# Hybrid attention layer followed by a routed mixture of 32 experts

A Trainium2 kernel in raw Bass, and a series of changes to it. Each change is traced through the code, then its result is given.

The kernel runs three kinds of attention over 256 tokens, projects and normalises the result, and routes each token to four of 32 experts. Each engine has its own instruction stream, and hand-placed semaphores order them. The experts run in 16 pairs: the sync engine streams gate-up weights in four chunks into `gu_slot[par]` and down weights into the single `dn_slot`, the tensor engine gathers, multiplies and combines, and the scalar and vector engines move PSUM results and apply the activation. An expert with more than 64 tokens runs up to three extra blocks, counted in `nx`, and the tensor engine adds one to `xcomb` at the end of each. Before the sync engine overwrites a weight slot it waits on `guc` or `dn_used` for the main pass and on `xcomb` for the extra blocks.

## The inputs

The reference program's inputs, by name, type and shape:

~~~text
x: float32 [1, 256, 1024]
w_in: float32 [1, 1024, 2844]
b_in: float32 [1, 2844]
cmp_pos_k: float32 [1, 32, 64]
cmp_pos_v: float32 [1, 32, 64]
cmp_w1_k: float32 [1, 2048, 128]
cmp_w2_k: float32 [1, 128, 64]
cmp_w1_v: float32 [1, 2048, 128]
cmp_w2_v: float32 [1, 128, 64]
g_out: float32 [1, 1024]
w_out: float32 [1, 1024, 1024]
ln1_g: float32 [1, 1024]
ln1_b: float32 [1, 1024]
router_w: float32 [1, 1024, 32]
router_b: float32 [1, 32]
w_gate_up: float32 [1, 32, 1024, 2048]
b_gate_up: float32 [1, 32, 2048]
w_down: float32 [1, 32, 1024, 1024]
b_down: float32 [1, 32, 1024]
ln2_g: float32 [1, 1024]
ln2_b: float32 [1, 1024]
~~~

## The kernel

This version passes the check below. Parts that the changes do not touch are left out, as marked.

~~~python
from contextlib import ExitStack
import concourse.bass as bass
from concourse import mybir
ALU = mybir.AluOpType
ACT = mybir.ActivationFunctionType
AX = mybir.AxisListType
F32 = mybir.dt.float32
U32 = mybir.dt.uint32
I32 = mybir.dt.int32
P = 128
TOKENS = 256
TB = TOKENS // P
D = 1024
KT = D // P
DH = 64
CMP_LEN, CMP_STRIDE, CMP_BLOCKS = 32, 16, 16
N_EXPERTS = 32
TOP_K = 4
PAIRS = N_EXPERTS // 2
SLOTS = 64
EXPERTS_PADDED = N_EXPERTS + 2
GU_CHUNKS = 4
DN_CHUNKS = 4
ALPHA = 2.0 ** 0.25
SCALE = DH ** -0.5
LN_EPS, RMS_EPS = 1e-5, 1e-6
LIMIT, SWIGLU_ALPHA = 7.0, 1.702
MASKED = -1e30
NOT_ROUTED = -4096.0
GELU_C = 0.7978845608028654
C_Q, C_KC, C_VC, C_KS, C_VS, C_KW, C_VW, C_GATE = 0, 512, 640, 768, 896, 1024, 1152, 1280
C_FQ, C_FK, C_FV, C_FF, C_BQ, C_BK, C_BV, D_IN = 1304, 1560, 1816, 2072, 2076, 2332, 2588, 2844
V_SEL, V_WIN, V_GATE, V_FOX, V_F, V_SB, V_COLS = 0, 128, 256, 280, 536, 540, 796
def slope(head):
    return 2.0 ** (-8.0 * (head + 1) / 8)
def hybrid_layer(nc, x, w_in, b_in, pos_k, pos_v, w1_k, w2_k, w1_v, w2_v, g_out, w_out, ln1_g, ln1_b,
                 router_w, router_b, w_gu, b_gu, w_dn, b_dn, ln2_g, ln2_b, out):
    with ExitStack() as ctx:
        def sb(name, cols, dt=F32):
            return ctx.enter_context(nc.sbuf_tensor(name, [P, cols], dt))
        def sem(name):
            return ctx.enter_context(nc.semaphore(name))
        GU = KT * 2 * D
        WB = sb("WB", 2 * GU + KT * D)
        reg_b, reg_a, reg_dn = WB[:, 0:GU], WB[:, GU:2 * GU], WB[:, 2 * GU:2 * GU + KT * D]
        gu_slot = [reg_a.rearrange("p (k n) -> p k n", k=KT), reg_b.rearrange("p (k n) -> p k n", k=KT)]
        dn_slot = reg_dn.rearrange("p (k n) -> p k n", k=KT)
        w_in_sb = WB[:, GU:GU + KT * D_IN].rearrange("p (k n) -> p k n", k=KT)
        wo_sb = dn_slot
        def carver(region):
            at = [0]
            def take(cols, **shape):
                a = region[:, at[0]:at[0] + cols]
                at[0] += cols
                if shape:
                    names = " ".join(shape)
                    a = a.rearrange(f"p ({names}) -> p {names}", **shape)
                return a
            return take
        X = sb("X", TB * D)
        x_sb = X[:, :].rearrange("p (b d) -> p b d", b=TB)
# ... lines 62 to 89 left out
        CT = take(TB * P, b=TB, t=P)
# ... lines 91 to 95 left out
        K = sb("K", 1170)
# ... lines 97 to 128 left out
        V = take(TB * V_COLS, b=TB, c=V_COLS)
# ... lines 130 to 140 left out
        L = [take(768) for _ in range(3)]
        PT = [take(768) for _ in range(2)]
# ... lines 143 to 154 left out
        VCZ = take(512, h=8, d=DH)
# ... lines 156 to 179 left out
        PB = [ctx.enter_context(nc.psum_tensor(f"PB{i}", [P, 512], F32)) for i in range(8)]
# ... lines 181 to 212 left out
        NU = len(units)
        o_order = [("nsa", r) for r in range(4)] + [("fox", 0), ("fox", 1), ("sb", 0), ("sb", 1)]
        o_index = {k: i for i, k in enumerate(o_order)}
        def need(eng, what):
            n, v = ready[what]
            eng.wait_ge(s[n], v)
        def chain(eng, name):
            n = [0]
            def link(ins):
                n[0] += 1
                ins.then_inc(s[name], 1)
                eng.wait_ge(s[name], n[0])
            return link
        SMALLS = [0]
        @block.sync
        def _(sp_):
# ... lines 229 to 239 left out
            sp.dma_start(wo_sb[:, 4:8, :], w_out[0, 512:1024, :].rearrange("(r p) n -> p r n", p=P)).then_inc(s["wo_ld"], 16)
            sp.wait_ge(s["pv"], NU + 2)
            sp.wait_ge(s["ssqm"], 6)
            sp.wait_ge(s["oscaled"], 8)
            sp.wait_ge(s["rms_in"], 1)
            for t, src in ((lng, ln1_g), (lnb, ln1_b)):
                sp.dma_start(t, src[0:1, :].broadcast_to([P, D])).then_inc(s["ln_ld"], 16)
            sp.dma_start(rw, router_w[0].rearrange("(k p) e -> p k e", p=P)).then_inc(s["ln_ld"], 16)
            gu_v = w_gu[0].rearrange("e (k p) n -> e p k n", p=P)
            dn_v = w_dn[0].rearrange("e (k p) n -> e p k n", p=P)
            def load_gu(i, par, c):
                kk = KT // GU_CHUNKS
                src = gu_v[2 * i + par] if isinstance(i, int) else gu_v[bass.ds(2 * i + par, 1)].rearrange("e p k n -> (e p) k n")
                sp.dma_start(gu_slot[par][:, kk * c:kk * c + kk, :], src[:, kk * c:kk * c + kk, :]).then_inc(s_gul[par][c], 16)
            def load_dn(i, par, c):
                kk = KT // DN_CHUNKS
                src = dn_v[2 * i + par] if isinstance(i, int) else dn_v[bass.ds(2 * i + par, 1)].rearrange("e p k n -> (e p) k n")
                sp.dma_start(dn_slot[:, kk * c:kk * c + kk, :], src[:, kk * c:kk * c + kk, :]).then_inc(s_dnl[par][c], 16)
            def count_extra_blocks(e):
                n = sp.value_load(nx[0:1, e:e + 1] if isinstance(e, int) else nx[0:1, bass.ds(e, 1)], min_val=0, max_val=3)
                sp.reg_add(xcount, xcount, n)
            def extra_blocks_over():
                sp.wait_ge(s["xcomb"], sp.snap(xcount, min_val=1, max_val=97))
            xcount = sp.alloc_register("sp_extra_blocks")
            sp.reg_mov(xcount, 1)
            for par in range(2):
                for c in range(GU_CHUNKS):
                    load_gu(0, par, c)
            sp.wait_ge(s["op"], 12)
            for c in range(DN_CHUNKS):
                load_dn(0, 0, c)
            sp.dma_start(bgu[0:N_EXPERTS, :], b_gu[0]).then_inc(s["bgu_ld"], 16)
            sp.wait_ge(s["ysz"], 1)
            sp.dma_start(ysb[0:N_EXPERTS, :, :], b_dn[0].rearrange("e (h d) -> e h d", h=2)).then_inc(s["bdn_ld"], 16)
            sp.wait_ge(s["routed"], 1)
            count_extra_blocks(0)
            extra_blocks_over()
            for c in range(DN_CHUNKS):
                sp.wait_ge(s["dn_used"], c + 1)
                load_dn(0, 1, c)
            with sp.Fori(1, PAIRS) as i:
                for par in range(2):
                    extra_blocks_over()
                    for c in range(GU_CHUNKS):
                        sp.wait_ge(s["guc"], i * (2 * GU_CHUNKS) + (par * GU_CHUNKS + c + 1 - 2 * GU_CHUNKS))
                        load_gu(i, par, c)
                    count_extra_blocks(2 * i + par - 1)
                    extra_blocks_over()
                    for c in range(DN_CHUNKS):
                        sp.wait_ge(s["dn_used"], i * (2 * DN_CHUNKS) + (par * DN_CHUNKS + c + 1 - DN_CHUNKS))
                        load_dn(i, par, c)
            sp.wait_ge(s["guc"], N_EXPERTS * GU_CHUNKS)
            for t, src in ((fg, ln2_g), (fb, ln2_b)):
                sp.dma_start(t, src[0:1, :].broadcast_to([P, D])).then_inc(s["ln2_ld"], 16)
            for b in range(TB):
                sp.wait_ge(s["fout"], b + 1)
                sp.dma_start(out[0, P * b:P * b + P, :], yf[:, b, :]).then_inc(s["outd"], 16)
            sp.wait_ge(s["outd"], 16 * TB)
        @block.gpsimd
        def _(pool):
            link = chain(pool, "p_self")
            sel_op = pool.affine_select
            link(pool.memset(ident, 0.0))
            sel_op(out=ident, in_=ident, compare_op=ALU.not_equal, fill=1.0, base=0, pattern=[[-1, P]],
                   channel_multiplier=1).then_inc(s["cst"], 1)
            link(pool.memset(causal, 0.0))
            link(sel_op(out=causal[:, 0:P], in_=causal[:, 0:P], compare_op=ALU.is_ge, fill=MASKED, base=0,
                        pattern=[[-1, P]], channel_multiplier=1))
            sel_op(out=causal[:, P:384], in_=causal[:, P:384], compare_op=ALU.is_ge, fill=MASKED, base=P,
                   pattern=[[-1, 256]], channel_multiplier=1).then_inc(s["tables"], 1)
            pool.iota(dist[:, 0:P], [[1, P]], base=0, channel_multiplier=-1,
                      allow_small_or_imprecise_dtypes=True).then_inc(s["tables"], 1)
            pool.iota(dist[:, P:384], [[1, 256]], base=-P, channel_multiplier=-1,
                      allow_small_or_imprecise_dtypes=True).then_inc(s["tables"], 1)
            for t in (kzs, kzw, fkz, bqz, kv2[0], kv2[1]):
                pool.memset(t, 0.0).then_inc(s["zer"], 1)
# ... lines 316 to 321 left out
            pool.iota(iota_s, [[1, SLOTS]], base=0, channel_multiplier=0,
                      allow_small_or_imprecise_dtypes=True).then_inc(s["tables"], 1)
            pool.iota(pidx, [[0, SLOTS]], base=0, channel_multiplier=1,
                      allow_small_or_imprecise_dtypes=True).then_inc(s["tables"], 1)
            link(pool.memset(avail, 1.0))
            sel_op(out=avail[:, 0:1], in_=avail[:, 0:1], compare_op=ALU.is_ge, fill=0.0, base=-(CMP_LEN - 1),
# ... lines 328 to 334 left out
            pool.iota(dc, [[-P, TB], [CMP_STRIDE, 16]], base=CMP_LEN - 1, channel_multiplier=-1,
                      allow_small_or_imprecise_dtypes=True).then_inc(s["masks"], 1)
            link(pool.memset(vmask, 1.0))
            link(sel_op(out=vmask, in_=vmask, compare_op=ALU.is_ge, fill=0.0, base=0, pattern=[[-16, 8]],
# ... lines 339 to 367 left out
        def _(act):
            link = chain(act, "a_self")
            def small(dst, src):
                SMALLS[0] += 16
                act.dma_start(dst, src).then_inc(s["smalls"], 16)
            col = lambda v: v.rearrange("(p a) -> p a", a=1)
            with nc.allow_non_contiguous_dma(reason="vectors laid over partitions"):
                for name in ("kc", "vc", "ks", "kw", "fq0", "fq1", "fk0", "fk1", "bq0", "bq1", "bk0", "bk1"):
                    c = fdict[name][1]
                    small(bT[:, bcol[name]:bcol[name] + 1], col(b_in[0, c:c + P]))
                for g in range(2):
                    for r in range(4):
                        h = 4 * g + r
                        small(bT[64 * g:64 * g + 64, bcol[f"q{r}"]:bcol[f"q{r}"] + 1], col(b_in[0, DH * h:DH * h + DH]))
                        small(gT[64 * g:64 * g + 64, r:r + 1], col(g_out[0, DH * h:DH * h + DH]))
                for k in range(4, 8):
                    small(gT[:, k:k + 1], col(g_out[0, P * k:P * k + P]))
            for name, (c, n, at, _) in toks.items():
                small(bV[:, at:at + n], b_in[0:1, c:c + n].broadcast_to([P, n]))
            small(posr[0:16, :], pos_k[0].rearrange("(j a) d -> j (a d)", a=2))
            small(posr[16:32, :], pos_v[0].rearrange("(j a) d -> j (a d)", a=2))
            small(w2sb[:, 0:DH], w2_k[0])
            small(w2sb[:, DH:2 * DH], w2_v[0])
            small(rb, router_b[0:1, :].broadcast_to([P, N_EXPERTS]))
            for b in (1, 3):
                act.wait_ge(s["xt_ps"], b + 1)
                act.activation(xT[:, 2 * b:2 * b + 2, :].rearrange("p k t -> p (k t)"), PB[b][:, :], ACT.Copy)\
                   .then_inc(s["xt_sb"], 1)
            act.wait_ge(s["smalls"], SMALLS[0])
            act.wait_ge(s["zer"], 6)
            def bias_copy(dst, src, name, p0, p1):
                return act.activation(dst, src, ACT.Identity, bias=bT[p0:p1, bcol[name]:bcol[name] + 1])
            for n, name in enumerate(outputs):
                if name not in by_act:
                    continue
                act.wait_ge(s["proj"], n + 1)
                ps = PB[n % 8]
                if name in ("kc", "vc"):
                    d = kv2[0 if name == "kc" else 1]
                    bias_copy(d[0:64, 0, 0:256], ps[0:64, 0:256], name, 0, 64)
                    bias_copy(d[64:128, 1, 0:255], ps[64:128, 1:256], name, 64, 128)
                    bias_copy(d[64:128, 0, 0:255], ps[0:64, 1:256], name, 0, 64)
                    bias_copy(d[0:64, 1, 0:256], ps[64:128, 0:256], name, 64, 128).then_inc(s["ev_act"], 1)
                elif name in ("bk0", "bk1"):
                    bias_copy(bk[:, int(name[-1]), :], ps[:, 0:256], name, 0, 128).then_inc(s["ev_act"], 1)
                else:
                    d = {"ks": kzs, "kw": kzw, "fk0": fkz[:, 0], "fk1": fkz[:, 1]}[name]
                    bias_copy(d[0:64, 0, :], ps[0:64, 0:256], name, 0, 64)
# ... lines 416 to 427 left out
            def exps(u):
                act.wait_ge(s["ttr"], u + 1)
                l = L[u % 3]
                for c, (a, b) in enumerate(((0, 128), (128, 256), (256, 512), (512, 768))):
                    ins = act.activation(l[:, a:b], l[:, a:b], ACT.Exp, bias=nmx[u % 3][:, c:c + 1],
                                         accum_out=sm[u % 3][:, c:c + 1])
                ins.then_inc(s["exp"], 1)
            def pta(u):
                act.wait_ge(s["pts"], 2 * u + 1)
                if u >= 2:
                    act.wait_ge(s["pv"], u - 1)
                act.activation(PT[u % 2][:, 0:384], PB[4][:, 0:384], ACT.Copy).then_inc(s["pta"], 1)
            def squares(i):
                kind, r = o_order[i]
                last = {"nsa": 2 * r + 2, "fox": 9 + r, "sb": NU + 1 + r}[kind]
                act.wait_ge(s["pv"], last)
                ps = PB[6 + i % 2][:, 0:256]
                g = {"nsa": 0, "fox": 1, "sb": 2}[kind]
                first = r == 0
                if not first:
                    act.wait_ge(s["ssq_acc"], sum(1 for k, rr_ in o_order[:i] if rr_ > 0))
                link(act.activation(ssq[:, g, :] if first else sq, ps, ACT.Square))
                act.activation(oT[:, i, :], ps, ACT.Copy, scale=gT[:, i:i + 1]).then_inc(s["oscaled"], 1)
# ... lines 451 to 486 left out
            def slots_to_sbuf(h, n):
                act.wait_ge(s["ga"], n)
                act.activation(xg[:, 4 * h:4 * h + 4, :].rearrange("p k s -> p (k s)"), PB[6 + h][:, :], ACT.Copy)\
                   .then_inc(s["xg_ok"], 1)
# ... lines 491 to 494 left out
            with act.Fori(0, PAIRS) as i:
                for e in range(2):
# ... lines 497 to 512 left out
                    act.activation(ysb[64 * e:64 * e + 64, 0, :], PB[7][0:64, :], ACT.Copy)
                    act.activation(ysb[64 * e:64 * e + 64, 1, :], PB[7][64:128, :], ACT.Copy).then_inc(s["ysb_ok"], 1)
                    n = act.value_load(nx[0:1, bass.ds(2 * i + e, 1)], min_val=0, max_val=3)
                    with act.If(n > 0):
                        with act.Fori(0, n):
                            act.reg_add(xcount, xcount, 1)
                            xc = act.snap(xcount, min_val=1, max_val=96)
                            act.wait_ge(s["xga"], xc)
                            act.activation(xgx[:, :, :].rearrange("p k s -> p (k s)"), PB[6][:, :], ACT.Copy)\
                               .then_inc(s["xxg"], 1)
                            act.wait_ge(s["xct"], xc)
                            act.activation(CTx[:, :, :].rearrange("p b t -> p (b t)"), PB[7][:, 0:256], ACT.Copy)\
                               .then_inc(s["xctd"], 1)
                            act.wait_ge(s["xgok"], xc)
                            act.activation(sg, gt, ACT.Sigmoid, scale=SWIGLU_ALPHA).then_inc(s["xsig"], 1)
                            act.wait_ge(s["xat"], xc)
                            act.activation(actT[:, :, :].rearrange("p c s -> p (c s)"), PB[6][:, :], ACT.Copy)\
                               .then_inc(s["xactT"], 1)
                            act.wait_ge(s["xy"], xc)
                            act.activation(yx, PB[7][:, :], ACT.Copy).then_inc(s["xyd"], 1)
                    act.nop()
        @block.tensor
        def _(pe):
            mm_, tr = pe.matmul, pe.transpose
            def mm(o, l, r, start, stop):
                return mm_(o, l, r, start=start, stop=stop, skip_group_check=True)
# ... lines 539 to 546 left out
            pe.wait_ge(s["smalls"], SMALLS[0])
            tr(PB[7][:, 0:32], posr[0:32, :], ident[0:32, 0:32]).then_inc(s["posload"], 1)
            pe.wait_ge(s["xt_sb"], 4)
            for n, name in enumerate(outputs):
# ... lines 551 to 587 left out
            mm(PB[1][:, 4:8], le_ones[:, P:256], lf[:, 0, :], False, False)
            mm(PB[1][:, 4:8], le_ones[:, 0:P], lf[:, 1, :], False, True).then_inc(s["clq"], 1)
            for h in range(4):
                ps = PB[2 + h // 2][:, 256 * (h % 2):256 * (h % 2) + 256]
# ... lines 592 to 599 left out
            mm(PB[5][64:128, 0:32], w2sb[:, 0:DH], hidT[:, 0:32], True, True)
            mm(PB[6][:, 0:DH], hidV, w2sb[:, DH:2 * DH], True, True).then_inc(s["kcv"], 1)
            pe.wait_ge(s["kcv_sb"], 1)
            for b in range(TB):
# ... lines 604 to 611 left out
            def scores(u):
                kind, r = units[u]
                q, kz = {"sel": (qn, kzs), "win": (qn, kzw), "fox": (fq, fkz[:, r] if kind == "fox" else None)}[kind]
                if u >= 2:
                    pe.wait_ge(s["ttr"], u - 1)
                else:
                    pe.wait_ge(s["fb_ok"], 1)
                b0, b1 = PB[2 * (u % 2)], PB[2 * (u % 2) + 1]
                mm(b0[:, 0:256], q[:, r, 0:P], kz[:, :, 0:P], True, True)
                mm(b1[:, :], q[:, r, P:256], kz[:, :, :], True, True).then_inc(s["sc"], 1)
            def transposes(u):
                pe.wait_ge(s["scaled"], u + 1)
                l = L[u % 3]
                for h in range(2):
                    if u >= 1:
                        pe.wait_ge(s["pta" if h == 0 else "ptb"], u)
                    elif h == 0:
                        pe.wait_ge(s["pct_sb"], 1)
                    tr(PB[4 + h][:, 0:P], l[:, P * h:P * h + P], ident)
                    tr(PB[4 + h][:, P:256], l[:, 256 + 256 * h:384 + 256 * h], ident)
                    tr(PB[4 + h][:, 256:384], l[:, 384 + 256 * h:512 + 256 * h], ident).then_inc(s["pts"], 1)
# ... lines 633 to 656 left out
            for j in range(2):
                pe.wait_ge(s["ttr"], NU)
                mm(PB[2 * j][:, 0:256], bk[:, j, P:256], bqz[:, j, :, P:256], True, True)
                mm(PB[2 * j + 1][:, :], bk[:, j, 0:P], bqz[:, j, :, :], True, True).then_inc(s["zs"], 1)
            for j in range(2):
                pe.wait_ge(s["spm"], j + 1)
                v0 = PB[2 * j + 1][:, :].rearrange("p (h t) -> p h t", h=2)
                mm(PB[2 * j + 1][:, :], neg_ge, sp[j][:, 0:512], True, False)
                mm(v0[:, :, P:256], le_ones[:, P:256], sp[j][:, 512:768], False, True)
                mm(PB[2 * j][:, 0:256], neg_ge, sp[j][:, 512:768], True, True).then_inc(s["incl"], 1)
            for j in range(2):
                i = 6 + j
# ... lines 669 to 677 left out
            for g in range(3):
                for b in range(TB):
                    mm(PB[0][:, 2 * g + b:2 * g + b + 1], ssq[:, g, P * b:P * b + P], ones1, g == 0 and b == 0,
                       True).then_inc(s["ssqm"], 1)
            pe.wait_ge(s["wo_ld"], 48)
            pe.wait_ge(s["oscaled"], 8)
# ... lines 684 to 704 left out
                pe.wait_ge(s["x1tsb"], 2 * b + 2)
                for k in range(KT):
                    ins = mm(PB[b][:, 0:N_EXPERTS], x1T[:, k, P * b:P * b + P], rw[:, k, :], k == 0, k == KT - 1)
                ins.then_inc(s["lgt"], 1)
            pe.wait_ge(s["route"], 2)
            mm(PB[2][:, 0:32], before[:, 0:P], msk[:, 0, :], True, False)
            mm(PB[2][:, 32:64], before[:, P:256], msk[:, 0, :], False, False)
            mm(PB[2][:, 32:64], before[:, 0:P], msk[:, 1, :], False, False)
            mm(PB[2][:, 64:96], before[:, P:256], msk[:, 0, :], False, False)
            mm(PB[2][:, 64:96], before[:, P:256], msk[:, 1, :], False, True).then_inc(s["cntp"], 1)
            pe.wait_ge(s["routed"], 2)
            for b in range(TB):
                ins = tr(PB[4][0:N_EXPERTS, P * b:P * b + P], lg[:, b, :], ident)
            ins.then_inc(s["wt_ps"], 1)
            pe.wait_ge(s["wt_sb"], 1)
            pe.wait_ge(s["bdn_ld"], 16)
            acc = lambda b, h: PB[2 * b + h]
            for b in range(TB):
                if b == 1:
                    ins.then_inc(s["xcomb"], 1)
                for h in range(2):
                    ins = mm(acc(b, h)[:, :], CT[0:N_EXPERTS, b, :], ysb[0:N_EXPERTS, h, :], True, False)
            ins.then_inc(s["accinit"], 1)
            def gather(h):
                for k in range(4):
                    for b in range(TB):
                        ins = mm(PB[6 + h][:, P * k:P * k + P], x_sb[:, b, P * (4 * h + k):P * (4 * h + k) + P],
                                 oh[:, b, :], k == 0 and b == 0, b == TB - 1)
                ins.then_inc(s["ga"], 1)
            def combine():
                for b in range(TB):
                    for h in range(2):
                        ins = mm(acc(b, h)[:, :], CT[:, b, :], ysb[:, h, :], False, False)
                ins.then_inc(s["comb"], 1)
            def gate_up(e, xs, w, chunk_waits):
                for c in range(GU_CHUNKS):
                    chunk_waits(c)
                    if c == 0:
                        for n in range(4):
                            mm(PB[4 + n // 2][64 * (n % 2):64 * (n % 2) + 64, :], sel[:, e, :],
                               bgu[:, 512 * n:512 * n + 512], True, False)
                    for k in range(2 * c, 2 * c + 2):
                        for n in range(4):
                            ins = mm(PB[4 + n // 2][64 * (n % 2):64 * (n % 2) + 64, :], xs(k),
                                     w[:, k, 512 * n:512 * n + 512], False, k == KT - 1)
                    yield ins
            def down(chunk_waits):
                for c in range(DN_CHUNKS):
                    chunk_waits(c)
                    for k in range(2 * c, 2 * c + 2):
                        for h in range(2):
                            ins = mm(PB[7][64 * h:64 * h + 64, :], actT[:, k % 4, 64 * (k // 4):64 * (k // 4) + 64],
                                     dn_slot[:, k, 512 * h:512 * h + 512], k == 0, k == KT - 1)
                    yield ins
            def act_transposes():
                for c in range(4):
                    ins = tr(PB[6][:, P * c:P * c + P], act_sb[:, P * c:P * c + P], ident)
                return ins
            pe.wait_ge(s["ohs"], 1)
            gather(0)
# ... lines 765 to 768 left out
            with pe.Fori(0, PAIRS) as i:
                for e in range(2):
# ... lines 771 to 773 left out
                    def gu_waits(c, e=e):
                        pe.wait_ge(s_gul[e][c], 16 * i + 16)
                    for ins in gate_up(e, lambda k, e=e: xg[:, k, 64 * e:64 * e + 64], gu_slot[e], gu_waits):
                        ins.then_inc(s["guc"], 1)
                    if e == 0:
                        pe.wait_ge(s["ysb_ok"], 2 * i + 1)
                        combine()
                        tr(PB[6][:, 0:P], ohw[:, 0, :], ident)
                        tr(PB[6][:, P:256], ohw[:, 1, :], ident).then_inc(s["ct"], 1)
                        pe.wait_ge(s["ct_sb"], i + 1)
                    else:
                        pe.wait_ge(s["ohs"], i + 2)
                        pe.wait_ge(s["ysb_ok"], 2 * i + 2)
                        gather(0)
                        gather(1)
# ... lines 789 to 793 left out
                    def dn_waits(c, e=e):
                        pe.wait_ge(s_dnl[e][c], 16 * i + 16)
# ... lines 796 to 798 left out
                    with pe.If(n > 0):
                        with pe.Fori(0, n):
                            pe.reg_add(xcount, xcount, 1)
                            xc = pe.snap(xcount, min_val=1, max_val=96)
                            pe.wait_ge(s["xoh"], xc)
                            pe.wait_ge(s["ysb_ok"], E1 + 1)
                            for k in range(KT):
                                for b in range(TB):
# ... lines 807 to 811 left out
                            ins.then_inc(s["xct"], 1)
                            pe.wait_ge(s["xxg"], xc)
                            for ins in gate_up(e, lambda k: xgx[:, k, :], gu_slot[e], lambda c: None):
                                pass
                            ins.then_inc(s["xgu"], 1)
                            pe.wait_ge(s["xact"], xc)
                            act_transposes().then_inc(s["xat"], 1)
                            pe.wait_ge(s["xactT"], xc)
                            pe.wait_ge(s["xctd"], xc)
                            for ins in down(lambda c: None):
                                pass
                            ins.then_inc(s["xy"], 1)
                            pe.wait_ge(s["xyd"], xc)
                            for b in range(TB):
                                for h in range(2):
                                    ins = mm(acc(b, h)[:, :], CTx[64 * h:64 * h + 64, b, :], yx[64 * h:64 * h + 64, :],
                                             False, False)
                            ins.then_inc(s["xcomb"], 1)
                    pe.nop()
            pe.wait_ge(s["ysb_ok"], 2 * PAIRS + 1)
            combine()
        @block.vector
        def _(dve):
# ... lines 835 to 958 left out
            def ptb(u):
                dve.wait_ge(s["pts"], 2 * u + 2)
                if u >= 2:
                    dve.wait_ge(s["pv"], u - 1)
                cp(PT[u % 2][:, 384:768], PB[5][:, 0:384]).then_inc(s["ptb"], 1)
            def add_square(i):
                kind, r = o_order[i]
                if r > 0:
                    dve.wait_ge(s["oscaled"], i + 1)
                    a = ssq[:, {"nsa": 0, "fox": 1, "sb": 2}[kind], :]
                    tt(a, a, sq, ALU.add).then_inc(s["ssq_acc"], 1)
                    dve.wait_ge(s["ssq_acc"], sum(1 for _, q in o_order[:i + 1] if q > 0))
# ... lines 971 to 1005 left out
            def norm(v, src, b, stats, powered, n, g, bt, dst, last, loaded):
                dve.bn_stats(st[:, 12 * b:12 * b + 6], v[:, b, 0:512])
                link(dve.bn_stats(st[:, 12 * b + 6:12 * b + 12], v[:, b, 512:1024]))
                o = 24 + 4 * b
                link(dve.bn_aggr(st[:, o:o + 2], st[:, 12 * b:12 * b + 12]))
                ts(st[:, o + 1:o + 2], st[:, o + 1:o + 2], LN_EPS, None, ALU.add).then_inc(s[stats], 1)
                dve.wait_ge(s[powered], b + 1)
                link(ts(v[:, b, :], v[:, b, :], st[:, o:o + 1], st[:, o + 2:o + 3], ALU.subtract, ALU.mult))
                dve.wait_ge(s[loaded], n)
                link(tt(v[:, b, :], v[:, b, :], g, ALU.mult))
                tt(dst[:, b, :], v[:, b, :], bt, ALU.add).then_inc(s[last], 1)
            n = 0
            for b in range(TB):
                for h in range(2):
                    for g in range(3):
                        dve.wait_ge(s["op"], n + 1)
                        yh = y[:, b, 512 * h:512 * h + 512]
                        n += 1
                        stt(yh, PB[1 + (n - 1) % 6][:, :], rms[:, 2 * g + b:2 * g + b + 1], yh, ALU.mult, ALU.add)\
                            .then_inc(s["ymix"], 1)
                        dve.wait_ge(s["ymix"], n)
                norm(y, None, b, "lnstat", "lnp", 48, lng, lnb, x_sb, "x1ok", "ln_ld")
            dve.wait_ge(s["x1ok"], 2)
            dve.memset(ysb, 0.0).then_inc(s["ysz"], 1)
            dve.memset(posm[:, N_EXPERTS:, :], NOT_ROUTED)
            dve.memset(wts[:, N_EXPERTS:, :], 0.0)
            for b in range(TB):
                dve.wait_ge(s["lgt"], b + 1)
                link(tt(lg[:, b, :], PB[b][:, 0:N_EXPERTS], rb, ALU.add))
                link(dve.max(m8[:, b, :], lg[:, b, :]))
                link(dve.max_index(idx8[:, 8 * b:8 * b + 8], m8[:, b, :], lg[:, b, :]))
                ts(lg[:, b, :], lg[:, b, :], m8[:, b, 0:1], None, ALU.subtract).then_inc(s["ract"], 1)
                link(cp(idx4f[:, 4 * b:4 * b + 4], idx8[:, 8 * b:8 * b + 4]))
                link(tt(oh4[:, b, :, :], iota_s[:, 0:N_EXPERTS].unsqueeze(2).broadcast_to([P, N_EXPERTS, 4]),
                        idx4f[:, 4 * b:4 * b + 4].unsqueeze(1).broadcast_to([P, N_EXPERTS, 4]), ALU.is_equal))
                dve.tensor_reduce(msk[:, b, :], oh4[:, b, :, :], AX.X, ALU.add).then_inc(s["route"], 1)
            dve.wait_ge(s["route"], 2)
            for b in range(TB):
                dve.wait_ge(s["rsum"], b + 1)
                link(dve.tensor_tensor_reduce(lg[:, b, :], lg[:, b, :], msk[:, b, :], 1.0, 0.0, ALU.mult, ALU.add,
                                              row1[:, b:b + 1]))
                link(dve.reciprocal(row1[:, b:b + 1], row1[:, b:b + 1]))
                link(ts(lg[:, b, :], lg[:, b, :], row1[:, b:b + 1], None, ALU.mult))
                link(cp(wts[:, 0:N_EXPERTS, b], lg[:, b, :]))
            dve.wait_ge(s["cntp"], 1)
            n1, n2 = oh4[:, 0, 0:8, :].rearrange("p e k -> p (e k)"), oh4[:, 0, 8:16, :].rearrange("p e k -> p (e k)")
            link(ts(n1, PB[2][:, 64:96], float(SLOTS), None, ALU.is_gt))
            link(stt(n2, PB[2][:, 64:96], 2.0 * SLOTS, n1, ALU.is_gt, ALU.add))
            link(stt(nx[:, 0:N_EXPERTS], PB[2][:, 64:96], 3.0 * SLOTS, n2, ALU.is_gt, ALU.add))
            for b in range(TB):
                pm = posm[:, 0:N_EXPERTS, b]
                link(stt(pm, PB[2][:, 32 * b:32 * b + 32], -NOT_ROUTED, msk[:, b, :], ALU.add, ALU.mult))
                ts(pm, pm, NOT_ROUTED, None, ALU.add).then_inc(s["routed"], 1)
            dve.wait_ge(s["routed"], 2)
            def one_hots(step):
                ins = None
                for e in range(2):
                    for b in range(TB):
                        pc, wc = curp[:, 2 * e + b:2 * e + b + 1], curw[:, 2 * e + b:2 * e + b + 1]
                        ts(oh[:, b, 64 * e:64 * e + 64], iota_s, pc, None, ALU.is_equal)
                        ins = ts(ohw[:, b, 64 * e:64 * e + 64], iota_s, pc, wc, ALU.is_equal, ALU.mult)
                ins.then_inc(s["ohs"], 1)
            def expert_rows():
                for e in range(2):
                    ins = ts(sel[:, e, :], pidx, ecnt[:, e:e + 1], None, ALU.is_equal)
                ins.then_inc(s["oht"], 1)
            cp(curp, posm[:, 0:2, :].rearrange("p e b -> p (e b)"))
            cp(curw, wts[:, 0:2, :].rearrange("p e b -> p (e b)"))
            dve.memset(ecnt[:, 0:1], 0.0)
            link(dve.memset(ecnt[:, 1:2], 1.0))
            one_hots(0)
            expert_rows()
            dve.wait_ge(s["accinit"], 1)
            dve.memset(ysb, 0.0)
            dve.memset(CT, 0.0).then_inc(s["ysb_ok"], 1)
            def activations(gu_ready, g_ok, clip, upg, sig, done):
                gu_ready()
                ts(gt, PB[4][:, :], LIMIT, None, ALU.min).then_inc(s[g_ok[0]], 1)
                ts(ut, PB[5][:, :], LIMIT, -LIMIT, ALU.min, ALU.max).then_inc(s[clip[0]], 1)
                dve.wait_ge(s[clip[0]], clip[1])
                stt(ut, ut, 1.0, gt, ALU.add, ALU.mult).then_inc(s[upg[0]], 1)
                dve.wait_ge(s[upg[0]], upg[1])
                dve.wait_ge(s[sig[0]], sig[1])
                tt(act_sb, ut, sg, ALU.mult).then_inc(s[done], 1)
            xcount = dve.alloc_register("dve_extra_blocks")
            dve.reg_mov(xcount, 0)
            with dve.Fori(0, PAIRS) as i:
                for e in range(2):
                    E1 = 2 * i + (e + 1)
                    activations(lambda: dve.wait_ge(s["guc"], E1 * GU_CHUNKS), ("g_ok", 0), ("clip", E1), ("upg", E1),
                                ("sig", E1), "act")
                    if e == 0:
                        cp(curp, posm[:, bass.ds(2 * i + 2, 2), :].rearrange("p e b -> p (e b)"))
                        cp(curw, wts[:, bass.ds(2 * i + 2, 2), :].rearrange("p e b -> p (e b)")).then_inc(s["cur"], 1)
                        dve.wait_ge(s["cur"], i + 1)
                        dve.wait_ge(s["ct"], i + 1)
                        dve.wait_ge(s["ga"], 2 * i + 2)
                        one_hots(1)
                    n = dve.value_load(nx[0:1, bass.ds(2 * i + e, 1)], min_val=0, max_val=3)
                    with dve.If(n > 0):
                        cp(curx, posm[:, bass.ds(2 * i + e, 1), :].rearrange("p e b -> p (e b)"))
                        cp(xw, wts[:, bass.ds(2 * i + e, 1), :].rearrange("p e b -> p (e b)")).then_inc(s["xin"], 1)
                        with dve.Fori(0, n):
                            dve.reg_add(xcount, xcount, 1)
                            xc = dve.snap(xcount, min_val=1, max_val=96)
                            dve.drain()
                            ts(curx, curx, -float(SLOTS), None, ALU.add).then_inc(s["xcur"], 1)
                            dve.wait_ge(s["xcur"], xc)
                            for b in range(TB):
                                ts(ohx[:, b, :], iota_s, curx[:, b:b + 1], None, ALU.is_equal)
# ... lines 1116 to 1118 left out
                            ins.then_inc(s["xoh"], 1)
                            activations(lambda: dve.wait_ge(s["xgu"], xc), ("xgok", 0), ("xclip", xc), ("xupg", xc),
                                        ("xsig", xc), "xact")
                    dve.nop()
                    if e == 1:
                        ts(ecnt, ecnt, 2.0, None, ALU.add).then_inc(s["cse"], 1)
# ... lines 1125 to 1134 left out
_INS = ['x', 'w_in', 'b_in', 'cmp_pos_k', 'cmp_pos_v', 'cmp_w1_k', 'cmp_w2_k', 'cmp_w1_v', 'cmp_w2_v', 'g_out', 'w_out',
        'ln1_g', 'ln1_b', 'router_w', 'router_b', 'w_gate_up', 'b_gate_up', 'w_down', 'b_down', 'ln2_g', 'ln2_b']
_OUTS = [((1, 256, 1024), 'float32')]
def kernel(**inputs):
# ... lines 1139 to 1144 left out
    for name in _INS:
        a = _np.ascontiguousarray(inputs[name])
        arrays[f"in_{name}_dram"] = a
        args.append(nc.dram_tensor(f"in_{name}_dram", a.shape, _mybir.dt.from_np(a.dtype), kind="ExternalInput").ap())
    for i, (shape, dtype) in enumerate(_OUTS):
        dt = _mybir.dt.from_np(_np.dtype(dtype))
        args.append(nc.dram_tensor(f"out_{i}_dram", shape, dt, kind="ExternalOutput").ap())
# ... lines 1152 to 1155 left out
~~~

## The check

Each version is built for the chip and then run in the instruction-level simulator with its race detector on. The run must end, and the outputs must be finite and agree with the reference within bounds. A version can fail by a data race (a PSUM bank conflict among them), a semaphore race, a deadlock, NaN or inf, wrong values, a read of memory that it has not written, or a refusal by the build. The simulator fills memory that was never written with NaN and refuses most reads of bytes that still belong to an earlier tile.

## Change 1, to the kernel above

~~~diff
--- before.py
+++ after.py
@@ -5,6 +5,7 @@
 ACT = mybir.ActivationFunctionType
 AX = mybir.AxisListType
 F32 = mybir.dt.float32
+BF16 = mybir.dt.bfloat16
 U32 = mybir.dt.uint32
 I32 = mybir.dt.int32
 P = 128
@@ -27,6 +28,7 @@
 LIMIT, SWIGLU_ALPHA = 7.0, 1.702
 MASKED = -1e30
 NOT_ROUTED = -4096.0
+N_ROWS, G_OUT_COL = 57, 49
 GELU_C = 0.7978845608028654
 C_Q, C_KC, C_VC, C_KS, C_VS, C_KW, C_VW, C_GATE = 0, 512, 640, 768, 896, 1024, 1152, 1280
 C_FQ, C_FK, C_FV, C_FF, C_BQ, C_BK, C_BV, D_IN = 1304, 1560, 1816, 2072, 2076, 2332, 2588, 2844
@@ -258,8 +260,10 @@
             def count_extra_blocks(e):
                 n = sp.value_load(nx[0:1, e:e + 1] if isinstance(e, int) else nx[0:1, bass.ds(e, 1)], min_val=0, max_val=3)
                 sp.reg_add(xcount, xcount, n)
-            def extra_blocks_over():
-                sp.wait_ge(s["xcomb"], sp.snap(xcount, min_val=1, max_val=97))
+            def extra_blocks_over(xc):
+                sp.wait_ge(s["xcomb"], xc)
+            def counted():
+                return sp.snap(xcount, min_val=1, max_val=97)
             xcount = sp.alloc_register("sp_extra_blocks")
             sp.reg_mov(xcount, 1)
             for par in range(2):
@@ -273,20 +277,26 @@
             sp.dma_start(ysb[0:N_EXPERTS, :, :], b_dn[0].rearrange("e (h d) -> e h d", h=2)).then_inc(s["bdn_ld"], 16)
             sp.wait_ge(s["routed"], 1)
             count_extra_blocks(0)
-            extra_blocks_over()
+            xc = counted()
             for c in range(DN_CHUNKS):
                 sp.wait_ge(s["dn_used"], c + 1)
+                if c == 0:
+                    extra_blocks_over(xc)
                 load_dn(0, 1, c)
             with sp.Fori(1, PAIRS) as i:
                 for par in range(2):
-                    extra_blocks_over()
+                    xc = counted()
                     for c in range(GU_CHUNKS):
                         sp.wait_ge(s["guc"], i * (2 * GU_CHUNKS) + (par * GU_CHUNKS + c + 1 - 2 * GU_CHUNKS))
+                        if c == 0:
+                            extra_blocks_over(xc)
                         load_gu(i, par, c)
                     count_extra_blocks(2 * i + par - 1)
-                    extra_blocks_over()
+                    xc = counted()
                     for c in range(DN_CHUNKS):
                         sp.wait_ge(s["dn_used"], i * (2 * DN_CHUNKS) + (par * DN_CHUNKS + c + 1 - DN_CHUNKS))
+                        if c == 0:
+                            extra_blocks_over(xc)
                         load_dn(i, par, c)
             sp.wait_ge(s["guc"], N_EXPERTS * GU_CHUNKS)
             for t, src in ((fg, ln2_g), (fb, ln2_b)):
~~~

On the sync engine the wait on `xcomb` moves behind the first chunk's wait on `guc` or `dn_used`, with `xcount` snapped beforehand by `counted()`, and three unused constants are added. Two things are to be checked: whether every `load_gu` and `load_dn` still follows the `xcomb` wait its slot needs, and whether each `xc` holds the count of extra blocks due at its snap.

In every loop the body now reads: wait on `guc` or `dn_used`, then `if c == 0:` `extra_blocks_over(xc)`, then the load. The Trainium skill's page "DMA: Bandwidth & Descriptors" states that a semaphore wait happens on the issuing sequencer before dispatch. Chunk 0 therefore goes out behind both waits, and chunks 1 to 3 come later in the same stream. Swapping the waits adds no circle, because both semaphores are raised by experts whose weights are already loaded. Each slot keeps its guard.

`xcount` starts at 1, and the tensor engine gives `xcomb` one increment under `if b == 1:`, then one per extra block. After `count_extra_blocks(0)` the snap is 1 + nx[0], which guards expert 0's `dn_slot`. At `i` = 1, `par` = 0 the snap is again 1 + nx[0], for `gu_slot[0]` of expert 0. After `count_extra_blocks(1)` it is 1 + nx[0] + nx[1], for expert 1's `dn_slot`. Each `xc` is snapped after the add it needs, and no `reg_add` falls between a snap and its wait. The three constants issue no instruction.

Verdict: it passes the check.

Result: the version passed the check.

## Change 2, on top of change 1

~~~diff
--- before.py
+++ after.py
@@ -5,7 +5,6 @@
 ACT = mybir.ActivationFunctionType
 AX = mybir.AxisListType
 F32 = mybir.dt.float32
-BF16 = mybir.dt.bfloat16
 U32 = mybir.dt.uint32
 I32 = mybir.dt.int32
 P = 128
@@ -28,7 +27,6 @@
 LIMIT, SWIGLU_ALPHA = 7.0, 1.702
 MASKED = -1e30
 NOT_ROUTED = -4096.0
-N_ROWS, G_OUT_COL = 57, 49
 GELU_C = 0.7978845608028654
 C_Q, C_KC, C_VC, C_KS, C_VS, C_KW, C_VW, C_GATE = 0, 512, 640, 768, 896, 1024, 1152, 1280
 C_FQ, C_FK, C_FV, C_FF, C_BQ, C_BK, C_BV, D_IN = 1304, 1560, 1816, 2072, 2076, 2332, 2588, 2844
@@ -1036,6 +1034,7 @@
                         dve.wait_ge(s["ymix"], n)
                 norm(y, None, b, "lnstat", "lnp", 48, lng, lnb, x_sb, "x1ok", "ln_ld")
             dve.wait_ge(s["x1ok"], 2)
+            dve.memset(CTx, 0.0)
             dve.memset(ysb, 0.0).then_inc(s["ysz"], 1)
             dve.memset(posm[:, N_EXPERTS:, :], NOT_ROUTED)
             dve.memset(wts[:, N_EXPERTS:, :], 0.0)
@@ -1050,6 +1049,7 @@
                         idx4f[:, 4 * b:4 * b + 4].unsqueeze(1).broadcast_to([P, N_EXPERTS, 4]), ALU.is_equal))
                 dve.tensor_reduce(msk[:, b, :], oh4[:, b, :, :], AX.X, ALU.add).then_inc(s["route"], 1)
             dve.wait_ge(s["route"], 2)
+            dve.memset(CT, 0.0).then_inc(s["ysz"], 1)
             for b in range(TB):
                 dve.wait_ge(s["rsum"], b + 1)
                 link(dve.tensor_tensor_reduce(lg[:, b, :], lg[:, b, :], msk[:, b, :], 1.0, 0.0, ALU.mult, ALU.add,
@@ -1085,9 +1085,6 @@
             link(dve.memset(ecnt[:, 1:2], 1.0))
             one_hots(0)
             expert_rows()
-            dve.wait_ge(s["accinit"], 1)
-            dve.memset(ysb, 0.0)
-            dve.memset(CT, 0.0).then_inc(s["ysb_ok"], 1)
             def activations(gu_ready, g_ok, clip, upg, sig, done):
                 gu_ready()
                 ts(gt, PB[4][:, :], LIMIT, None, ALU.min).then_inc(s[g_ok[0]], 1)
~~~

The vector engine gains a zeroing of `CTx` and zeroes `CT` earlier, the later `accinit` wait with its zeroing of `ysb` and `CT` and its `ysb_ok` increment is removed, and three constants go. Two things are to be checked: whether `ysb_ok` can reach every value that the tensor engine waits for, and whether `CT` and `ysb` make the first `combine()` add nothing to the sums that the `accinit` matmuls start.

The scalar engine raises `ysb_ok` once per expert, on the copy from `PB[7][64:128, :]`: 32 increments. The tensor engine waits for `2 * i + 1`, for `2 * i + 2`, and last for `2 * PAIRS + 1`, which is 33. The removed `dve.memset(CT, 0.0).then_inc(s["ysb_ok"], 1)` supplied the extra increment, and supplied it first.

At `i` = 0, `e` = 0 the tensor engine finishes `gate_up` and parks at `pe.wait_ge(s["ysb_ok"], 2 * i + 1)`: it needs 1 and the count is 0. Expert 0's increment rides on a copy of what `down` writes to `PB[7]`, and `down` comes after that wait in the same stream. The transposes that raise `ct` come after it too, so the vector engine parks at `dve.wait_ge(s["ct"], i + 1)`. The sync engine parks on `dn_used` for `down` chunks that never run. The circle is closed.

A second fault lies behind it. Rows 0 to 31 of `CT` and `ysb` keep the operands of the `accinit` matmuls, so the first `combine()` would add the `b_dn` term again. It stands after the parked wait and is never reached.

Verdict: it deadlocks.

Result: the version deadlocked.

~~~text
DeadlockException: Deadlock detected!
simulate(): machine quiescent with 29 timeline(s) still parked — deadlock:
  core 0 I-101: parked on SemWait { wait: SyncWait { sync_type: semaphore, id: 201, ant_name: Some("s_dn_used"), wait_mode: sem_ge_imm, wait_value: Some(1), wait_reg: None }, receive_overhead_ns: 0 }
  core 0 I-1488: parked on DeviceAcquire { device: Engine { engine: PE, component: WAIT_STAGE }, role: OTHER, parts: DeviceParts { mask: 65535, mode: 0 } }
  core 0 I-1488: parked on SemWait { wait: SyncWait { sync_type: semaphore, id: 179, ant_name: Some("s_ysb_ok"), wait_mode: sem_ge_reg, wait_value: None, wait_reg: Some("PE_tmp_1485") }, receive_overhead_ns: 29 }
  core 0 I-1489: parked on DeviceAcquire { device: Engine { engine: PE, component: WAIT_STAGE }, role: OTHER, parts: DeviceParts { mask: 65535, mode: 0 } }
[cut]
~~~

## Change 3, to the kernel above

~~~diff
--- before.py
+++ after.py
@@ -255,13 +255,16 @@
                 kk = KT // DN_CHUNKS
                 src = dn_v[2 * i + par] if isinstance(i, int) else dn_v[bass.ds(2 * i + par, 1)].rearrange("e p k n -> (e p) k n")
                 sp.dma_start(dn_slot[:, kk * c:kk * c + kk, :], src[:, kk * c:kk * c + kk, :]).then_inc(s_dnl[par][c], 16)
-            def count_extra_blocks(e):
-                n = sp.value_load(nx[0:1, e:e + 1] if isinstance(e, int) else nx[0:1, bass.ds(e, 1)], min_val=0, max_val=3)
-                sp.reg_add(xcount, xcount, n)
-            def extra_blocks_over():
-                sp.wait_ge(s["xcomb"], sp.snap(xcount, min_val=1, max_val=97))
+            def not_in_extra_blocks(e, counted):
+                n = sp.value_load(nx[0:1, bass.ds(e, 1)] if not isinstance(e, int) else nx[0:1, e:e + 1], min_val=0, max_val=3)
+                with sp.If(n > 0):
+                    if counted:
+                        sp.reg_add(xcount, xcount, n)
+                    xc = sp.snap(xcount, min_val=1, max_val=96)
+                    sp.wait_ge(s["xcomb"], xc)
+                sp.nop()
             xcount = sp.alloc_register("sp_extra_blocks")
-            sp.reg_mov(xcount, 1)
+            sp.reg_mov(xcount, 0)
             for par in range(2):
                 for c in range(GU_CHUNKS):
                     load_gu(0, par, c)
@@ -272,19 +275,17 @@
             sp.wait_ge(s["ysz"], 1)
             sp.dma_start(ysb[0:N_EXPERTS, :, :], b_dn[0].rearrange("e (h d) -> e h d", h=2)).then_inc(s["bdn_ld"], 16)
             sp.wait_ge(s["routed"], 1)
-            count_extra_blocks(0)
-            extra_blocks_over()
+            not_in_extra_blocks(0, True)
             for c in range(DN_CHUNKS):
                 sp.wait_ge(s["dn_used"], c + 1)
                 load_dn(0, 1, c)
             with sp.Fori(1, PAIRS) as i:
                 for par in range(2):
-                    extra_blocks_over()
+                    not_in_extra_blocks(2 * i + par - 2, False)
                     for c in range(GU_CHUNKS):
                         sp.wait_ge(s["guc"], i * (2 * GU_CHUNKS) + (par * GU_CHUNKS + c + 1 - 2 * GU_CHUNKS))
                         load_gu(i, par, c)
-                    count_extra_blocks(2 * i + par - 1)
-                    extra_blocks_over()
+                    not_in_extra_blocks(2 * i + par - 1, True)
                     for c in range(DN_CHUNKS):
                         sp.wait_ge(s["dn_used"], i * (2 * DN_CHUNKS) + (par * DN_CHUNKS + c + 1 - DN_CHUNKS))
                         load_dn(i, par, c)
@@ -385,7 +386,7 @@
             for name, (c, n, at, _) in toks.items():
                 small(bV[:, at:at + n], b_in[0:1, c:c + n].broadcast_to([P, n]))
             small(posr[0:16, :], pos_k[0].rearrange("(j a) d -> j (a d)", a=2))
-            small(posr[16:32, :], pos_v[0].rearrange("(j a) d -> j (a d)", a=2))
+            small(posr[32:48, :], pos_v[0].rearrange("(j a) d -> j (a d)", a=2))
             small(w2sb[:, 0:DH], w2_k[0])
             small(w2sb[:, DH:2 * DH], w2_v[0])
             small(rb, router_b[0:1, :].broadcast_to([P, N_EXPERTS]))
@@ -720,8 +721,6 @@
             pe.wait_ge(s["bdn_ld"], 16)
             acc = lambda b, h: PB[2 * b + h]
             for b in range(TB):
-                if b == 1:
-                    ins.then_inc(s["xcomb"], 1)
                 for h in range(2):
                     ins = mm(acc(b, h)[:, :], CT[0:N_EXPERTS, b, :], ysb[0:N_EXPERTS, h, :], True, False)
             ins.then_inc(s["accinit"], 1)
~~~

The sync engine's `xcomb` waits move into an `If` on each expert's `nx`, counting from zero without the tensor engine's initial increment, and `pos_v` is loaded into `posr[32:48, :]`. Two things are to be checked: whether every row of `posr[0:32, :]` that `tr` reads is written with its intended data, and whether `xcount` matches the `xcomb` increments due before each slot is reloaded.

`small(posr[0:16, :], ...)` fills rows 0 to 15 with `pos_k`, and the changed line puts `pos_v` in rows 32 to 47. The reader is `tr(PB[7][:, 0:32], posr[0:32, :], ident[0:32, 0:32])`, which takes rows 0 to 31. Rows 16 to 31 have lost the load that filled them. `pe.wait_ge(s["smalls"], SMALLS[0])` does not notice, because the moved load still adds its 16 to both sides.

A transpose puts row j of `posr` in column j of its output. Columns 16 to 31 of `PB[7][:, 0:32]` thus receive the simulator's fill of unwritten memory on all 128 partitions, half of the tile. `pos_v` was meant to stand there.

For the extra blocks, `xcount` now starts at 0 and the increment under `if b == 1:` is gone, so both counts start level. Each counted call adds nx[e], and each block raises `xcomb` by one; a skipped `If` omits an add of zero. That place holds, but the tensor engine transposes `posr` long before any expert runs, and NaN enters PSUM there.

Verdict: it produces NaN or inf.

Result: the version produced NaN or inf.

~~~text
NonfiniteError: PB7 has 2048 nan elements, 50%
~~~

## Change 4, to the kernel above

~~~diff
--- before.py
+++ after.py
@@ -255,13 +255,16 @@
                 kk = KT // DN_CHUNKS
                 src = dn_v[2 * i + par] if isinstance(i, int) else dn_v[bass.ds(2 * i + par, 1)].rearrange("e p k n -> (e p) k n")
                 sp.dma_start(dn_slot[:, kk * c:kk * c + kk, :], src[:, kk * c:kk * c + kk, :]).then_inc(s_dnl[par][c], 16)
-            def count_extra_blocks(e):
-                n = sp.value_load(nx[0:1, e:e + 1] if isinstance(e, int) else nx[0:1, bass.ds(e, 1)], min_val=0, max_val=3)
-                sp.reg_add(xcount, xcount, n)
-            def extra_blocks_over():
-                sp.wait_ge(s["xcomb"], sp.snap(xcount, min_val=1, max_val=97))
+            def not_in_extra_blocks(e, counted):
+                n = sp.value_load(nx[0:1, bass.ds(e, 1)] if not isinstance(e, int) else nx[0:1, e:e + 1], min_val=0, max_val=3)
+                with sp.If(n > 0):
+                    if counted:
+                        sp.reg_add(xcount, xcount, n)
+                    xc = sp.snap(xcount, min_val=1, max_val=96)
+                    sp.wait_ge(s["xcomb"], xc)
+                sp.nop()
             xcount = sp.alloc_register("sp_extra_blocks")
-            sp.reg_mov(xcount, 1)
+            sp.reg_mov(xcount, 0)
             for par in range(2):
                 for c in range(GU_CHUNKS):
                     load_gu(0, par, c)
@@ -272,19 +275,17 @@
             sp.wait_ge(s["ysz"], 1)
             sp.dma_start(ysb[0:N_EXPERTS, :, :], b_dn[0].rearrange("e (h d) -> e h d", h=2)).then_inc(s["bdn_ld"], 16)
             sp.wait_ge(s["routed"], 1)
-            count_extra_blocks(0)
-            extra_blocks_over()
+            not_in_extra_blocks(0, True)
             for c in range(DN_CHUNKS):
                 sp.wait_ge(s["dn_used"], c + 1)
                 load_dn(0, 1, c)
             with sp.Fori(1, PAIRS) as i:
                 for par in range(2):
-                    extra_blocks_over()
+                    not_in_extra_blocks(2 * i + par - 2, False)
                     for c in range(GU_CHUNKS):
                         sp.wait_ge(s["guc"], i * (2 * GU_CHUNKS) + (par * GU_CHUNKS + c + 1 - 2 * GU_CHUNKS))
                         load_gu(i, par, c)
-                    count_extra_blocks(2 * i + par - 1)
-                    extra_blocks_over()
+                    not_in_extra_blocks(2 * i + par - 1, True)
                     for c in range(DN_CHUNKS):
                         sp.wait_ge(s["dn_used"], i * (2 * DN_CHUNKS) + (par * DN_CHUNKS + c + 1 - DN_CHUNKS))
                         load_dn(i, par, c)
@@ -720,8 +721,6 @@
             pe.wait_ge(s["bdn_ld"], 16)
             acc = lambda b, h: PB[2 * b + h]
             for b in range(TB):
-                if b == 1:
-                    ins.then_inc(s["xcomb"], 1)
                 for h in range(2):
                     ins = mm(acc(b, h)[:, :], CT[0:N_EXPERTS, b, :], ysb[0:N_EXPERTS, h, :], True, False)
             ins.then_inc(s["accinit"], 1)
~~~

The sync engine now waits on `xcomb` only inside an `If` on the expert's `nx` count, and `xcount` and `xcomb` both start without the extra one. Two things are to be checked: whether `guc` and `dn_used` alone protect `gu_slot` and `dn_slot` when the `If` is skipped, and whether `xcount` equals the `xcomb` increments due at each wait that is taken.

When nx[e] is 0 the tensor engine's own `with pe.If(n > 0):` is skipped as well, so expert e's last reads of its weights are in the main pass. At `i` = 1, `par` = 0 the `guc` wait is for c + 1, chunk c of expert 0, and the `dn_used` wait is for c + 5, chunk c of expert 1. The `guc` increment sits on a chunk's last matmul. The Trainium skill's page "TensorE: Matmul & The Clock Gate" states that matmuls complete in program order, so earlier experts' extra blocks are finished by then too. The slots are safe without `xcomb`.

`xcount` starts at 0, and `xcomb` now rises only on the last matmul of each extra block. `not_in_extra_blocks(0, True)` makes `xcount` nx[0]; the `False` call for expert 0 waits for that same sum before `load_gu(1, 0, c)`. The `True` call for expert 1 makes it nx[0] + nx[1]. A skipped add would have been zero, so a taken wait always asks for the blocks through expert e exactly, between 1 and 3 × 32 = 96.

Verdict: it passes the check.

Result: the version passed the check.
